# A change to a kernel

A Trainium2 kernel in raw Bass. Each change is traced through the code before it is run; then its result is given, and at the end why.

## The inputs

From the reference program:

~~~python
D_MODEL = 1024
BATCH = 1
SEQ = 256
DEPTH = 2
N_DENSE = (DEPTH + 1) // 2
N_MOE = DEPTH // 2
MLA_HEADS = 8
MLA_NOPE = 64
MLA_ROPE = 32
MLA_QK = MLA_NOPE + MLA_ROPE
MLA_V = 64
MLA_Q_RANK = D_MODEL // 4
MLA_KV_RANK = D_MODEL // 4
ROPE_BASE = 10000.0
Q_BLOCK = 128
GLA_HEADS = 4
GLA_DK = 64
GLA_DV = 128
GLA_GATE_RANK = 16
GLA_TAU = 16.0
GLA_CHUNK = 16
POOL_WINDOWS = (2, 4, 8, 16)
POOL_GROUP = 128
POOL_WIDTH = 4 * POOL_GROUP
N_BRANCH = 3
BRANCH_WIDTH = 512
D_FF = 2816
N_EXPERTS = 8
TOP_K = 2
D_EXPERT = 1408
EPS = 1e-6
IN_SPLITS = (MLA_Q_RANK, MLA_KV_RANK, MLA_ROPE,
             GLA_HEADS * GLA_DK, GLA_HEADS * GLA_DK, GLA_HEADS * GLA_DV, GLA_GATE_RANK, GLA_HEADS * GLA_DV,
             POOL_WIDTH, N_BRANCH * D_MODEL)
D_IN = sum(IN_SPLITS)
kernel_name = 'hybrid_mla_gla_pool_gated_moe'
_drawn_inputs = setup_inputs
def setup_inputs(seed: int = 0) -> dict:
    key = jax.random.key(seed)
    ks = jax.random.split(key, 32)
    f32 = jnp.float32
    def w(k, shape, fan_in):
        return jax.random.normal(k, shape, f32) * fan_in ** -0.5
    def gain(k, shape):
        return 1.0 + 0.05 * jax.random.normal(k, shape, f32)
    x = jax.random.normal(ks[0], (BATCH, SEQ, D_MODEL), f32)
    offset = jax.random.randint(ks[1], (BATCH, 1), 0, 1024, dtype=jnp.int32)
    positions = jnp.arange(SEQ, dtype=jnp.int32)[None, :] + offset
    return {
        'x': x,
        'positions': positions,
        'g_mix': gain(ks[2], (DEPTH, D_MODEL)),
        'w_in': w(ks[3], (DEPTH, D_MODEL, D_IN), D_MODEL),
        'g_cq': gain(ks[4], (DEPTH, MLA_Q_RANK)),
        'w_uq': w(ks[5], (DEPTH, MLA_Q_RANK, MLA_HEADS * MLA_QK), MLA_Q_RANK),
        'g_ckv': gain(ks[6], (DEPTH, MLA_KV_RANK)),
        'w_ukv': w(ks[7], (DEPTH, MLA_KV_RANK, MLA_HEADS * (MLA_NOPE + MLA_V)), MLA_KV_RANK),
        'g_qk_q': gain(ks[8], (DEPTH, MLA_QK)),
        'g_qk_k': gain(ks[9], (DEPTH, MLA_QK)),
        'w_gla_gate_up': w(ks[10], (DEPTH, GLA_GATE_RANK, GLA_HEADS * GLA_DK), GLA_GATE_RANK),
        'b_gla_gate': 0.1 * jax.random.normal(ks[11], (DEPTH, GLA_HEADS * GLA_DK), f32),
        'g_gla_out': gain(ks[12], (DEPTH, GLA_DV)),
        'w_pool': w(ks[13], (DEPTH, len(POOL_WINDOWS), POOL_GROUP, POOL_GROUP), POOL_GROUP),
        'pool_scale': gain(ks[14], (DEPTH, POOL_WIDTH)),
        'w_branch': w(ks[15], (DEPTH, N_BRANCH, BRANCH_WIDTH, D_MODEL), BRANCH_WIDTH),
        'w_out': w(ks[16], (DEPTH, D_MODEL, D_MODEL), D_MODEL),
        'g_ffn': gain(ks[17], (DEPTH, D_MODEL)),
        'w_ffn_gate': w(ks[18], (N_DENSE, D_MODEL, D_FF), D_MODEL),
        'w_ffn_up': w(ks[19], (N_DENSE, D_MODEL, D_FF), D_MODEL),
        'w_ffn_down': w(ks[20], (N_DENSE, D_FF, D_MODEL), D_FF),
        'w_router': w(ks[21], (N_MOE, D_MODEL, N_EXPERTS), D_MODEL),
        'w_exp_gate': w(ks[22], (N_MOE, N_EXPERTS, D_MODEL, D_EXPERT), D_MODEL),
        'w_exp_up': w(ks[23], (N_MOE, N_EXPERTS, D_MODEL, D_EXPERT), D_MODEL),
        'w_exp_down': w(ks[24], (N_MOE, N_EXPERTS, D_EXPERT, D_MODEL), D_EXPERT),
    }
def setup_inputs(seed=0):
    import zlib
    import numpy as np
    out = dict(_drawn_inputs(seed))
    spreads = {}
    factors = {'g_cq': 3.548, 'g_ckv': 2.795, 'g_qk_q': 4.46, 'g_qk_k': 4.525}
    for name, (base, spread) in spreads.items():
        noise = np.random.default_rng([zlib.crc32(name.encode()), seed]).standard_normal(out[name].shape)
        drawn = base * np.exp(spread * noise) if base else spread * noise
        out[name] = __import__('jax').numpy.asarray(drawn.astype(out[name].dtype))
    for name, factor in factors.items():
        out[name] = (out[name] * factor).astype(out[name].dtype)
    return out
~~~

## The kernel

This version passes the check below. Parts that the changes do not touch are left out, as marked.

~~~python
import concourse.bass as bass
from concourse import mybir
from contextlib import ExitStack
import numpy as np
D, T, DEPTH, P = 1024, 256, 2, 128
KD = D // P
TT = T // P
H, NOPE, ROPE, DV = 8, 64, 32, 64
QK = NOPE + ROPE
HALF = ROPE // 2
RANK = D // 4
KR = RANK // P
GH, GDK, GDV, GRANK, GC = 4, 64, 128, 16, 16
TAU = 16.0
LEVELS = 8
WINDOWS = (2, 4, 8, 16)
NG = len(WINDOWS)
# ... lines 18 to 31 left out
C_G = C_U + NG * P
# ... lines 33 to 47 left out
BATCH_AFTER = {j: k for k, j in enumerate((7, 8, 9, 10, 13, 14, 15, 16))}
# ... lines 49 to 73 left out
    for e in range(NE):
        for j in range(HALVES):
            for what, x in expert_after(e, j):
                if what == "scatter":
                    for c in (2 * x, 2 * x + 1):
                        take(("scatter", e, c), c % 2)
                elif what == "tr":
                    take(("tr", e, x), x % 2)
                elif what == "gather":
                    for part in range(2):
                        take(("gather", BATCH_IN[e], x, part), part)
    return where, count
AUX, AUX_USES = place_aux()
def aux_use(r, *key):
    bank, n = AUX[key]
    return bank, AUX_USES[bank] * r + n
SLOT, NSLOT = 3072, 4
GB = P * max(n for _, n in GROUPS)
MB = 256
PIECES = 4
PARAMS = [("g_mix", DEPTH * KD), ("g_ffn", DEPTH * KD), ("g_cq", DEPTH * KR), ("g_ckv", DEPTH * KR),
          ("b_gla_gate", DEPTH * 2), ("g_gla_out", DEPTH), ("pool_scale", DEPTH * NG),
          ("g_qk_q", DEPTH), ("g_qk_k", DEPTH)]
PCOL, NPAR = {}, 0
for _n, _k in PARAMS:
# ... lines 99 to 105 stand in the diff
W_IN = {"va": (C_GV, 256), "vb": (C_GV + 256, 272), "cq": (C_Q, 256), "ckv": (C_KV, 288), "gq": (C_GQ, 256), "gk": (C_GK, 256),
        "oga": (C_OG, 256), "ogb": (C_OG + 256, 256), "ua": (C_U, 256), "ub": (C_U + 256, 256)}
GATE_LOADS = [f"g{i}" for i in range(12)]
BRANCH_LOADS = [f"br{n}{hf}" for n in (0, 2, 1) for hf in range(2)]
OUT_LOADS = [f"out{m}" for m in (0, 2, 1, 3)]
SPLIT = list(W_IN) + GATE_LOADS + BRANCH_LOADS + OUT_LOADS
SPLIT_NO = {name: i for i, name in enumerate(SPLIT)}
READER = {**{x: x for x in W_IN}, "ckv": "ckv1", "vb": "lr", **{x: f"b{x[2]}{x[3]}1" for x in BRANCH_LOADS},
          "out2": "w01", "out3": "w11"}
PIECE_WORDS = {x: KD // PIECES * W_IN[x][1] if x in W_IN else 512 for x in SPLIT}
OPEN = [f"g{i}" for i in range(0, 12, 2)] + ["out0", "out1"]
USED = [PIECES if x in OPEN else PIECES - 1 for x in SPLIT]
FIRST_ZEROS, MORE_ZEROS = 13, 5
assert len(UNIT_LOADS) % NSLOT == 0
def filled(segment, s):
    mixer, per = len(range(s, NL, NSLOT)), len(UNIT_LOADS) // NSLOT
    return [0, mixer, mixer + NDENSE * per, 2 * mixer + NDENSE * per][segment]
NB = 6
QUADS = [f"{a}{hf}" for a in range(TT) for hf in range(2)]
MIX_USES = (["hm00", "hm01", "va", "hm10", "hm11", "vb", "lr", "cq", "ckv0", "ckv1", "gq", "lt0", "lt1", "gk"]
# ... lines 126 to 134 stand in the diff
USES = [(L, u) for L in range(DEPTH) for u in MIX_USES]
USES[5:5] = [(-1, "par")]
def place_uses():
    where, count, ends, turn = {}, [0] * NB, [], 0
    for L, name in USES:
        b, turn = turn, (turn + 1) % NB
        where[(L, name)] = (b, count[b])
        count[b] += 1
        if name == MIX_USES[-1]:
            ends.append(list(count))
    return where, ends
USE, MIX_END = place_uses()
def hybrid_trunk(nc, A, out):
    F32, F32R, I32, U32, BF16 = (mybir.dt.float32, mybir.dt.float32r, mybir.dt.int32, mybir.dt.uint32,
                                 mybir.dt.bfloat16)
    ALU, ACT, AX = mybir.AluOpType, mybir.ActivationFunctionType, mybir.AxisListType
    ADD, SUB, MUL, MAX, MIN = ALU.add, ALU.subtract, ALU.mult, ALU.max, ALU.min
    ctx = ExitStack()
    with ctx:
        def sb(name, shape, dt=F32):
            return ctx.enter_context(nc.sbuf_tensor(name, shape, dt))
        def over(*wanted):
            with ExitStack() as tmp:
                return [tmp.enter_context(nc.sbuf_tensor(name, shape, dt)) for name, shape, dt in wanted]
        sems = {}
        def sem(name):
            if name not in sems:
                sems[name] = ctx.enter_context(nc.semaphore(name))
            return sems[name]
        ring = sb("ring", [P, NSLOT, SLOT])
# ... lines 165 to 200 left out
        PADW = max(WINDOWS)
        u = sb("u", [P, NG, PADW + T])
        hid_hi, = over(("hid_hi", [P, FT, T], F32R))
        hdT_hi, hdT_lo, htok_hi = over(("hdT_hi", [P, FT, CAP], F32R), ("hdT_lo", [P, FT, CAP], F32R), ("htok_hi", [P, TT, D], F32R))
        _, yA_hi, yA_lo = over(("scr_low", [P, 2048], F32), ("yA_hi", [P, KB, T], F32R), ("yA_lo", [P, KB, T], F32R))
        scr = sb("scr", [P, 2 * FT * CAP + TT * D])
        pwa = scr[:, 0:NG * (PADW + T)].rearrange("p (g t) -> p g t", g=NG)
        pwb = scr[:, 2048:2048 + NG * (PADW + T)].rearrange("p (g t) -> p g t", g=NG)
# ... lines 209 to 212 left out
        _, yB_hi, yB_lo = over(("qk_low", [P, 2048], F32), ("yB_hi", [P, KB, T], F32R), ("yB_lo", [P, KB, T], F32R))
        y_parts = {0: (yA_hi, yA_lo), 2: (yB_hi, yB_lo), 1: (yA_hi, yA_lo)}
        psel, _, selT = over(("psel", [P, TT, NE, CAP], F32R), ("qk_mid", [P, 512], F32), ("selT", [P, NE, T], F32R))
# ... lines 216 to 232 left out
        lower = sb("lower", [P, LEVELS - 2, T], mybir.dt.uint8)
        winf = sb("winf", [P, NG, PADW])
# ... lines 235 to 241 left out
        cnt = scr[:, 0:PADW].bitcast(I32)
        sloti = scr[:, PADW:PADW + CAP].bitcast(I32)
# ... lines 244 to 251 left out
        def inv_rms(w, a=None):
            return rns[:, 2 * w:2 * w + 2] if a is None else rns[:, 2 * w + a:2 * w + a + 1]
# ... lines 254 to 260 left out
        rdiag = u[:, 0, PADW:PADW + T]
# ... lines 262 to 272 left out
        _, rt8, rf8, msel, wt, pos = (us[:, P + i * TT * NE:P + (i + 1) * TT * NE].rearrange("p (a e) -> p a e", a=TT)
                                       for i in range(6))
# ... lines 275 to 287 left out
        def level(L, v):
            return LEVELS * L + v
        def use(L, name):
            b, n = USE[(L, name)]
            return PS[:, b, :], sem(f"bank_full{b}"), sem(f"bank_free{b}"), n
# ... lines 293 to 328 left out
        def round_hi(act, u, j, kind, n):
# ... lines 330 to 335 left out
            act.activation(split_parts(u, j)[0], ring[:, i % NSLOT, w0:w0 + words], ACT.Copy)\
               .then_inc(sem(f"hi_ready{b}"), 1)
        def rest_lo(dve, u, j):
# ... lines 339 to 342 left out
            dve.tensor_tensor(lo, ring[:, (j // 2) % NSLOT, w0:w0 + words], hi.bitcast(F32), SUB).then_inc(sem(f"lo_ready{b}"), 1)
# ... lines 344 to 351 left out
        def piece_done(eng, L, name, p):
# ... lines 353 to 361 left out
            else:
                _, full, _, n = use(before, READER[last])
# ... lines 364 to 366 left out
        def piece_of(L, name, p):
            n = PIECE_WORDS[name]
            s, _ = slot_of(L, name)
            return ring[:, s, p * n:(p + 1) * n], m_hi[:, p, 0:n], m_lo[:, p, 0:n]
        block = ctx.enter_context(nc.Block())
        @block.sync
        def _(sp):
# ... lines 374 to 378 left out
            def mixer_read(L, name):
# ... lines 380 to 382 left out
                _, full, _, n = use(L, LAST_USE[name])
# ... lines 384 to 386 left out
            def mixer_load(L, name):
                s, _ = slot_of(L, name)
                i = LOADS.index(name)
                if i == NSLOT - 1 and L == 0:
                    sp.wait_ge(use(-1, "par")[1], 1)
# ... lines 392 to 395 left out
                def put(src, cols, first=0):
                    kk = src.shape[0] // P
                    dst = ring[:, s, first:first + kk * cols].rearrange("p (k c) -> p k c", k=kk)
                    sp.dma_start(dst, kp(src)).then_inc(sem(f"slot_full{s}"), 16)
                if name == "va" and L == 0:
                    c0, cn = W_IN[name]
                    half = KD // 2 * cn
                    sp.dma_start(ring[:, s, 0:half].rearrange("p (k c) -> p k c", k=KD // 2), kp(w_in[L, 0:D // 2, c0:c0 + cn]))\
# ... lines 404 to 412 left out
                elif name == "pool":
                    dst = ring[:, s, 0:NG * P].rearrange("p (g c) -> p g c", g=NG)
# ... lines 415 to 424 left out
            def unit_loads(kind, wg, wu, wd, x, uo):
                wg, wu, wd = wg[x], wu[x], wd[x]
                for i, name in enumerate(UNIT_LOADS):
# ... lines 428 to 435 left out
                    if name[0] == "D":
                        src = wd[g0 * P:(g0 + gn) * P, :].rearrange("(k p) c -> p k c", p=P)
                        dst = ring[:, s, 0:gn * D].rearrange("p (k c) -> p k c", k=gn)
                    else:
                        w = wg if name[0] == "G" else wu
                        src = w[:, g0 * P:(g0 + gn) * P].rearrange("(k p) c -> p k c", p=P)
                        dst = ring[:, s, 0:KD * gn * P].rearrange("p (k c) -> p k c", k=KD)
                    sp.dma_start(dst, src).then_inc(sem(f"slot_full{s}"), 16)
            for i, name in enumerate(LOADS):
# ... lines 445 to 447 left out
                if i == 2:
# ... lines 449 to 451 left out
                    for x, g in enumerate(("g_qk_q", "g_qk_k")):
# ... lines 453 to 468 left out
            def store(passes):
                for i, c in enumerate(COLUMN_ORDER):
# ... lines 471 to 484 left out
        def _(pe):
            def begin(L, name):
                bank, full, free, n = use(L, name)
                if n >= 1:
                    pe.wait_ge(free, n)
                return bank, full
            def weights(L, name):
                s, r = slot_of(L, name)
                pe.wait_ge(sem(f"slot_full{s}"), 16 * r)
                return s
            def wslot(s, kk, cols):
                return ring[:, s, 0:kk * cols].rearrange("p (k c) -> p k c", k=kk)
            def evacuated(L, name):
                _, _, free, n = use(L, name)
                pe.wait_ge(free, n + 1)
            def turn_h(L, which, a, c):
                w = 2 * L + (which == "hf")
                bank, full = begin(L, f"{which}{a}{c}")
# ... lines 503 to 521 left out
            def by_pieces(L, name, groups, x_hi=h_hi, x_lo=h_lo, k0=0, total=KD, ahead={}, opening={}):
                cols = W_IN[name][1] if name in W_IN else 512
                per = PIECE_WORDS[name] // cols
                for p in range(PIECES):
# ... lines 526 to 530 left out
                    for g, (full, dsts) in enumerate(groups):
                        if p == 0 and g in opening:
                            opening[g]()
                        for x, (dst, c0, m, a) in enumerate(dsts):
                            for k in range(per):
                                kt = k0 + p * per + k
                                w = slice(c0, c0 + m)
                                t = slice(0, T) if a is None else slice(a * P, (a + 1) * P)
                                whi, wlo, xhi, xlo = hi[:, k, w], lo[:, k, w], x_hi[:, kt, t], x_lo[:, kt, t]
                                for y, (ww, xx) in enumerate(((whi, xhi), (whi, xlo), (wlo, xhi))):
                                    l, r = (ww, xx) if a is None else (xx, ww)
# ... lines 542 to 546 left out
            def token_after_token(L, name, dsts, fulls, x_hi=h_hi, x_lo=h_lo, k0=0, total=KD, between={}, source=None):
                cols = W_IN[name][1] if name in W_IN else 512
                per = PIECE_WORDS[name] // cols
                for a in range(TT):
                    for p in range(PIECES):
# ... lines 552 to 557 left out
                        for k in range(per):
# ... lines 559 to 562 left out
                            for y, (xx, ww) in enumerate(((x_hi, hi), (x_lo, hi), (x_hi, lo))):
                                mm = pe.matmul(dsts[a], xx[:, kt, t], ww[:, k, :],
                                               start=(kt == 0 and y == 0 and (a == 0 or fulls[0] is not None)),
# ... lines 566 to 568 left out
                    if a == 0 and fulls[0] is not None:
                        mm.then_inc(fulls[0], 1)
            def pair(L, name):
                bank, full = begin(L, name)
                by_pieces(L, name, [(full, [(bank[:, j * T:(j + 1) * T], j * P, P, None) for j in range(2)])])
            def by_tokens(L, name):
                bank, full = begin(L, name)
# ... lines 576 to 584 left out
            def parameters():
                pe.wait_ge(sem("params_in"), 16 * len(PARAMS))
                bank, full = begin(-1, "par")
                pe.transpose(bank[:, 0:NPAR], ring[0:NPAR, NSLOT - 1, 0:P], ident[0:NPAR, 0:NPAR]).then_inc(full, 1)
            def mixer(L):
# ... lines 590 to 592 left out
                bank, full = begin(L, "va")
# ... lines 594 to 598 left out
                bank, full = begin(L, "lr")
# ... lines 600 to 603 left out
                for a in range(TT):
                    bank, full = begin(L, f"ckv{a}")
# ... lines 606 to 608 left out
                for g in range(2):
                    bank, full = begin(L, f"lt{g}")
# ... lines 611 to 618 left out
                def from_latent(g, name, cols, w):
                    for x in QUADS:
                        a, hf = int(x[0]), int(x[1])
                        bank, full = begin(L, f"{name}{x}")
# ... lines 623 to 626 left out
                s = weights(L, "uq")
# ... lines 628 to 630 left out
                s = weights(L, "ukv")
# ... lines 632 to 634 left out
                bank, full = begin(L, "z")
# ... lines 636 to 641 left out
                def heads(name, src, ready):
                    for x in QUADS:
                        a, hf = int(x[0]), int(x[1])
                        bank, full = begin(L, f"{name}{x}")
                        pe.wait_ge(sem(ready), L + 1)
                        for i in range(4):
                            mm = pe.transpose(bank[0:QK, i * P:(i + 1) * P], src[:, a, 4 * hf + i, :], ident[:, :])
                        mm.then_inc(full, 1)
                heads("tq", qt, "q_turned")
                pair(L, "ua")
                heads("tk", kt_, "k_scaled")
                pair(L, "ub")
                def gate(i, ahead={}):
                    groups = []
                    if i == 0:
                        pe.wait_ge(sem("rnb_set"), 2 * L + 1)
                    for a in range(TT):
                        groups.append((sem(f"gate_full{a}"), [(PS[:, 6 + a, :], 0, 512, a)]))
                    def free(a):
                        pe.wait_ge(sem(f"gate_free{a}"), gate_no(L, i))
                    opening = {a: lambda a=a: free(a) for a in range(TT)} if i % 2 == 0 and gate_no(L, i) else {}
                    by_pieces(L, f"g{i}", groups, k0=i % 2 * 4, ahead=ahead, opening=opening)
                def scores(h):
                    bank, full = begin(L, f"s{h}")
# ... lines 666 to 669 left out
                def turn(h):
                    bank, full = begin(L, f"pt{h}")
# ... lines 672 to 675 left out
                def values(i):
                    bank, full = begin(L, f"o{i}")
                    for j in range(2):
                        h = 2 * i + j
                        evacuated(L, f"pt{h}")
                        o = bank[j * DV:(j + 1) * DV, 0:T]
                        pe.matmul(o, vt[:, 0, h * DV:(h + 1) * DV], PT[:, j, 0:T], start=True, stop=False)
                        mm = pe.matmul(o[:, P:T], vt[:, 1, h * DV:(h + 1) * DV], PT[:, j, T:3 * P], start=False, stop=True)
                    mm.then_inc(full, 1)
                def near(v):
# ... lines 686 to 690 left out
                    banks = [begin(L, f"v{v}c{c}") for c in range(2)]
                    x = qkd[:, v % 2, :]
                    for d in range(2):
                        for a in range(1 if v == LEVELS else TT):
                            for c, (bank, full) in enumerate(banks):
# ... lines 696 to 701 left out
                                elif v == LEVELS:
                                    mm = pe.matmul(bank[:, d * P:(d + 1) * P], x[rows, tok], x[rows, d * T + P:(d + 1) * T],
                                                   start=True, stop=True)
                                else:
                                    o, half = (2 * d + a) * 64, P if v < LEVELS - 1 else 64
# ... lines 707 to 709 left out
                                if d == 1 and a == (0 if v == LEVELS else TT - 1):
                                    mm.then_inc(full, 1)
                def within():
                    evacuated(L, f"v{LEVELS}c0")
                    evacuated(L, f"v{LEVELS}c1")
                    for a in range(TT):
                        bank, full = begin(L, f"go{a}")
                        for h in range(GH):
                            d, c = divmod(h, 2)
                            o = bank[:, h * GDV:(h + 1) * GDV]
                            values = [gvt[:, i, h * GDV:(h + 1) * GDV] for i in range(TT)]
                            if a:
                                pe.matmul(o, attn_far[:, c, d * P:(d + 1) * P], values[0], start=True, stop=False)
                            mm = pe.matmul(o, attn[:, c, d * T + a * P:d * T + (a + 1) * P], values[a], start=(a == 0), stop=True)
                        mm.then_inc(full, 1)
                def turn_y():
                    for a in range(TT):
                        bank, full = begin(L, f"yt{a}")
                        pe.wait_ge(sem("yb_ready"), 2 * L + a + 1)
                        for h in range(GH):
                            mm = pe.transpose(bank[:, h * P:(h + 1) * P], y_tok[:, a, h, :], ident[:, :])
                        mm.then_inc(full, 1)
                gate(0)
                scores(0), scores(1)
                gate(1)
                turn(0), turn(1)
                scores(2), scores(3)
                gate(2)
                values(0)
                turn(2), turn(3)
                scores(4), scores(5)
                gate(3)
                values(1)
                turn(4), turn(5)
                scores(6), scores(7)
# ... lines 745 to 759 stand in the diff
                gate(6)
                near(2), near(3)
                gate(7)
                near(4), near(5)
# ... lines 764 to 769 stand in the diff
                def branch(n, hf, ahead={}):
                    groups = []
                    for a in range(TT):
                        bank, full = begin(L, f"b{n}{hf}{a}")
                        groups.append((full, [(bank, 0, 512, a)]))
                    pe.wait_ge(sem("y_lo_ready"), (NBR + 1) * L + {0: 1, 2: 2, 1: 4}[n])
                    by_pieces(L, f"br{n}{hf}", groups, *y_parts[n], total=KB, ahead=ahead)
                def turn_merged(hf, tokens=range(TT)):
                    for a in tokens:
                        bank, full = begin(L, f"mt{hf}{a}")
                        pe.wait_ge(sem("merged"), 4 * L + 2 * hf + a + 1)
                        for i in range(4):
                            mm = pe.transpose(bank[:, i * P:(i + 1) * P],
                                              merged[:, a, (4 * hf + i) * P:(4 * hf + i + 1) * P], ident[:, :])
                        mm.then_inc(full, 1)
                def out_part(m, opened, ahead={}):
                    kh, c = divmod(m, 2)
                    if m == 3:
                        token_after_token(L, "out3", [b for b, _ in opened], [f for _, f in opened], mg_hi, mg_lo, 4,
                                          between={} if L < DEPTH - 1 else {
                                              (1, 1): [lambda: turn_h(L, "hf", 0, 1), lambda: logits(0, 0)],
                                              (1, 2): [lambda: logits(0, 1)], (1, 3): [lambda: logits(1, 0)]})
                    else:
                        by_pieces(L, f"out{m}", [(f, [(b, 0, 512, a)]) for a, (b, f) in enumerate(opened)], mg_hi, mg_lo, 4 * kh,
                                  ahead=ahead)
                def turn_first_half():
# ... lines 796 to 802 left out
                w0 = [begin(L, f"w0{a}") for a in range(TT)]
# ... lines 804 to 807 left out
                w1 = [begin(L, f"w1{a}") for a in range(TT)]
# ... lines 809 to 920 left out
            def first_gather(r, pair, tokens):
                e0, ne = BATCHES[0]
                n = ne * CAP
                for part, rows in enumerate((htok_hi, htok_lo)):
# ... lines 925 to 943 left out
            def gather(r, batch, k):
                e0, ne = BATCHES[batch]
                for part, rows in enumerate((htok_hi, htok_lo)):
# ... lines 947 to 998 left out
            def expert(r, e, n):
# ... lines 1000 to 1003 left out
                def last_down(r, n, j0):
                    g0, gn = GROUPS[-1]
                    both = [parts(expert_unit(n), j) for j in (j0, j0 + 1)]
                    for c in range(2):
                        for y, (hi, lo) in enumerate(both):
# ... lines 1009 to 1023 left out
                for batch, (e0, _) in enumerate(BATCHES):
# ... lines 1025 to 1093 left out
        def _(pool):
            step = Chain(pool, sem("pool_step"))
            pool.memset(zb[:], 0.0).then_inc(sem("zeros_ready"), 1)
            pool.memset(ring[:, NSLOT - 1, 0:P], 0.0).then_inc(sem("rows_clear"), 1)
            for t, v in ((ident, 0.0), (ones, 1.0), (eps, EPS)):
                pool.memset(t[:], v).then_inc(sem("pool_step"), 1)
# ... lines 1100 to 1106 left out
                pool.memset(t[:], v).then_inc(sem("pool_step"), 1)
# ... lines 1108 to 1114 left out
            select(maskc[:, 0:P], [[-1, P]], 0, 1, NEG)
            select(maskc[:, 2 * P:3 * P], [[-1, P]], 0, 1, NEG)
            for v in range(1, LEVELS - 1):
                r = 1 << (v - 1)
                x = qkd[:, 0, (v - 1) * 64:v * 64]
                x3 = x.rearrange("p (m r) -> p m r", r=r)
                select(x3, [[-2 * r, 64 // r], [0, r]], 0, 1, 0.0)
                select(x3, [[2 * r, 64 // r], [0, r]], r - 1, -1, 0.0)
                step(pool.tensor_copy(lower[:, v - 1, :].rearrange("p (n m) -> p n m", m=64),
                                      x.unsqueeze(1).broadcast_to([P, 4, 64])))
            pool.iota(cnt[:, :], pattern=[[1, PADW]], base=1, channel_multiplier=0).then_inc(sem("iotas"), 1)
            pool.iota(sloti[:, :], pattern=[[1, CAP]], base=0, channel_multiplier=0).then_inc(sem("iotas"), 1)
            for L in range(DEPTH):
                for x in ("gq", "gk"):
                    _, _, free, n = use(L, x)
                    pool.wait_ge(free, n + 1)
                def decayed(v):
                    pool.wait_ge(sem("upper_exp"), level(L, v))
                    if v > 2:
                        _, f, _, n = use(L, f"v{v - 2}c1")
                        pool.wait_ge(f, n + 1)
                    x, w = halves(qkd[:, v % 2, :], v), halves(wexp[:, v % 2, :], v)
                    q_, k_ = (halves(y[:, :, :].rearrange("p d t -> p (d t)"), v) for y in (gq, gk))
                    if v > 1:
                        pool.wait_ge(sem("lower_exp"), (LEVELS - 1) * L + v - 1)
# ... lines 1140 to 1165 stand in the diff
            pool.affine_select(out=tri, in_=tri, compare_op=ALU.is_ge, fill=0.0, base=-1, pattern=[[1, P]],
                               channel_multiplier=-1).then_inc(sem("tri_ready"), 1)
        @block.scalar
        def _(act):
            rows = ring[:, NSLOT - 1, 0:P]
            act.dma_start(gain, A["g_mix"][0:1, :].broadcast_to([P, D])).then_inc(sem("gain_in"), 16)
            act.wait_ge(sem("rows_clear"), 1)
            for name, n in PARAMS:
                r0 = PCOL[name]
                wide = QK if name in ("g_qk_q", "g_qk_k") else P
                src = A[name] if wide == QK else A[name].rearrange("l (k p) -> (l k) p", p=P)
                act.dma_start(rows[r0:r0 + n, 0:wide], src).then_inc(sem("params_in"), 16)
            act.dma_start(wgu[:, :, :], A["w_gla_gate_up"].rearrange("l r c -> r l c")).then_inc(sem("gu_in"), 16)
            act.dma_start(wr[:, :, :], A["w_router"][0].rearrange("(k p) e -> p k e", p=P)).then_inc(sem("router_in"), 16)
            def full(L, name):
                bank, f, free, n = use(L, name)
                act.wait_ge(f, n + 1)
                return bank, free
            def freed(L, name):
                _, _, free, n = use(L, name)
                act.wait_ge(free, n + 1)
            def pcol(name, i=0, rows=P):
                return par[0:rows, PCOL[name] + i:PCOL[name] + i + 1]
            def two(ap):
                return ap.rearrange("p (a t) -> p a t", a=2)
# ... lines 1191 to 1227 left out
            def mixer(L):
# ... lines 1229 to 1310 left out
                split(L, "ua", FIRST)
                out_gate(1)
                split(L, "ua", LAST)
# ... lines 1314 to 1324 left out
                split(L, "ub"), split(L, "g0")
# ... lines 1326 to 1332 left out
                def lower_exp(v):
                    act.wait_ge(sem("to_end"), (LEVELS - 1) * L + v - 1)
# ... lines 1335 to 1337 left out
                def gate(i, v=0):
                    following = f"g{i + 1}" if i < 11 else "br00"
                    split(L, following, [0, 1])
                    if v:
                        upper_exp(v), lower_exp(v)
                    split(L, following, [2])
                    if i == 1:
                        _, f, _, n = use(L, "tk11")
                        act.wait_ge(f, n + 1)
                    if i % 2:
                        for a in range(TT):
                            act.wait_ge(sem(f"gate_full{a}"), gate_no(L, i) + 1)
                            act.activation(gates[:, i // 2, a, :], PS[:, 6 + a, :], ACT.Tanh, scale=half_inv(L, a))\
                               .then_inc(sem(f"gate_free{a}"), 1)
                    split(L, following, LAST)
                def y_high(n):
                    if n == 2:
                        freed(L, "pl1")
                    act.activation(y_parts[n][0][:, :, :], ys[:, n * KB:(n + 1) * KB, :], ACT.Copy)\
                       .then_inc(sem("y_hi_ready"), 1)
                def yt_high(a):
                    if a == 0:
                        _, f, _, c = use(L, "b011")
# ... lines 1361 to 1369 left out
                def exps(h):
                    for a in range(TT):
                        if a == 0:
                            act.wait_ge(sem("nb_ready"), H * L + h + 1)
                        else:
                            freed(L, f"s{h}")
                        w = slice(0, P) if a == 0 else slice(P, 3 * P)
                        ins = act.activation(Pr[:, h % 3, w], Pr[:, h % 3, w], ACT.Exp, bias=nbs[:, h % 2, a:a + 1],
                                             scale=-1.0, accum_out=sums[:, h % 2, a:a + 1])
                    ins.then_inc(sem("exp_done"), 1)
                def turned(h):
                    bank, free = full(L, f"pt{h}")
                    if h >= 2:
                        _, f, _, n = use(L, f"o{(h - 2) // 2}")
                        act.wait_ge(f, n + 1)
                    act.activation(PT[:, h % 2, :], bank[:, 0:3 * P], ACT.Copy).then_inc(free, 1)
                def values(i):
                    bank, free = full(L, f"o{i}")
                    act.activation(ys[:, i, :], bank[:, 0:T], ACT.Copy).then_inc(free, 1)
                def pool_out(i):
                    bank, free = full(L, f"pl{i}")
                    for j in range(2):
                        ins = act.activation(ys[:, 2 * KB + 2 * i + j, :], bank[:, j * T:(j + 1) * T], ACT.Copy,
                                             scale=pcol("pool_scale", L * NG + 2 * i + j))
                    ins.then_inc(free, 1)
# ... lines 1395 to 1402 stand in the diff
                       .then_inc(sem("gsq_ready"), 1)
                y_high(2)
                gate(11)
                act.wait_ge(sem("go_sums"), L + 1)
                act.activation(rg[:, :, :], rg[:, :, :], ACT.Sqrt, bias=eps[:, 2:3], scale=4.0 / GDV).then_inc(sem("go_roots"), 1)
                split(L, "br01")
                split(L, "br20")
                split(L, "br21")
                yt_high(0), yt_high(1)
                split(L, "br10"), split(L, "br11")
                split(L, "out0", [0, 1])
                merged_high(0), merged_high(1)
                load_gain(w + 1)
                split(L, "out0", [2, 3])
                split(L, "out2", [0, 1])
                merged_high(2), merged_high(3)
                split(L, "out2", [2, 3])
                split(L, "out1")
                split(L, "out3", FIRST)
                high(w + 1, 0, 0), high(w + 1, 1, 0)
                if L == DEPTH - 1:
                    round_hi(act, (L, 0), 0, L, 0)
                split(L, "out3", LAST)
                if L == DEPTH - 1:
                    token_high(0, 0), token_high(1, 0)
# ... lines 1428 to 1476 left out
            def rows_out(n, r=None):
                if r is None:
                    wait_used(act, expert_unit(n), HALVES - 1)
                for c in range(2):
                    if r is not None and c == 0:
                        act.wait_ge(sem("first_columns"), r + 1)
                    elif r is not None:
# ... lines 1484 to 1541 left out
        def _(dve):
            step = Chain(dve, sem("dve_step"))
            def full(L, name):
                bank, f, free, n = use(L, name)
                dve.wait_ge(f, n + 1)
                return bank, free
            def freed(L, name):
                _, _, free, n = use(L, name)
# ... lines 1550 to 1554 left out
            def tables():
# ... lines 1556 to 1566 left out
                for j, shift in ((1, 0.25), (2, 0.0)):
                    step(dve.tensor_scalar(angk, ang[:, 0, :], 1 / TWO_PI, shift, MUL, ADD))
                    step(dve.tensor_scalar(angk, angk, magic, magic, ADD, SUB))
                    step(dve.scalar_tensor_tensor(ang[:, j, :], angk, -c1, ang[:, 0, :], MUL, ADD))
                    step(dve.scalar_tensor_tensor(ang[:, j, :], angk, -c2, ang[:, j, :], MUL, ADD))
                    step(dve.scalar_tensor_tensor(ang[:, j, :], angk, -c3, ang[:, j, :], MUL, ADD))
                    if shift:
                        step(dve.tensor_scalar(ang[:, j, :], ang[:, j, :], np.pi / 2, None, ADD))
# ... lines 1575 to 1579 left out
                for g, w in enumerate(WINDOWS):
                    step(dve.tensor_scalar(winf[:, g, :], cnt[:, :], float(w), 1.0 / w, MIN, MUL))
                dve.reciprocal(winf[:, :, :], winf[:, :, :]).then_inc(sem("windows"), 1)
                step(dve.tensor_copy(slots[:, :], sloti[:, :]))
                step(dve.tensor_scalar(slots[:, :], slots[:, :], BIG, None, ADD))
# ... lines 1585 to 1609 left out
            def turn_rope(x, tmp, by_cos, by_sin, last):
# ... lines 1611 to 1615 left out
                last(dve.tensor_tensor(x, x, tmp, ADD))
# ... lines 1617 to 1622 left out
            def low(w, a, c):
# ... lines 1624 to 1626 left out
                dve.tensor_tensor(h_lo[y], bank.rearrange("p (k t) -> p k t", t=P), h_hi[y].bitcast(F32), SUB).then_inc(free, 1)
            def token_low(a, c):
                d = slice(c * 512, (c + 1) * 512)
                dve.wait_ge(sem("htok_hi_ready"), norm_block(0, 0, 0) + a + 2 * c + 1)
                dve.tensor_tensor(htok_lo[:, a, d], xn[:, a, d], htok_hi[:, a, d].bitcast(F32), SUB).then_inc(sem("htok_lo_ready"), 1)
# ... lines 1632 to 1646 left out
            def split(L, name, pieces=range(PIECES)):
                for p in pieces:
                    dve.wait_ge(sem("m_hi_ready"), piece_no(L, name, p) + 1)
                    raw, hi, lo = piece_of(L, name, p)
                    dve.tensor_tensor(lo, raw, hi.bitcast(F32), SUB).then_inc(sem("m_lo_ready"), 1)
            FIRST, LAST = range(PIECES - 1), [PIECES - 1]
            def mixer(L):
# ... lines 1654 to 1659 left out
                def x_dense(a, c):
                    x = x_tok[:, a, c * 512:(c + 1) * 512]
                    dve.scalar_tensor_tensor(x, PS[:, 4 + 2 * a + c, :], inv_rms(w - 1, a), x, MUL, ADD).then_inc(sem("x_dense"), 1)
# ... lines 1663 to 1701 left out
                def out_gate(i):
# ... lines 1703 to 1705 left out
                    dve.scalar_tensor_tensor(y, th[:, :, :], 1.0, two(bank), ADD, MUL).then_inc(free, 1)
# ... lines 1707 to 1709 left out
                for a in range(TT):
                    freed(L, f"q{a}1")
                    dve.tensor_reduce(rq16[:, a * H:(a + 1) * H], sqs[a].rearrange("p (h c) -> p h c", h=H), AX.X, ADD)\
# ... lines 1713 to 1722 left out
                for a in range(TT):
                    dve.wait_ge(sem("kv_read"), 4 * L + 2 * a + 2)
                    step(dve.tensor_reduce(rk16[:, a * H:(a + 1) * H], sqs[a][:, 0:H * NOPE].rearrange("p (h c) -> p h c", h=H),
                                           AX.X, ADD))
                dve.tensor_tensor(rk16.rearrange("p (a h) -> p a h", a=TT), rk16.rearrange("p (a h) -> p a h", a=TT),
                                  sskr.unsqueeze(2).broadcast_to([P, TT, H]), ADD).then_inc(sem("k_sums"), 1)
                split(L, "ua", FIRST)
# ... lines 1730 to 1744 left out
                split(L, "ua", LAST)
                bank, free = full(L, "z")
                for d in range(2):
                    ins = dve.tensor_scalar(ztmp[:, d, :], bank[:, d * T:(d + 1) * T], pcol("b_gla_gate", 2 * L + d), None, ADD)
# ... lines 1749 to 1752 left out
                step(dve.scalar_tensor_tensor(ztmp[:, 0:2, :], ztmp[:, 0:2, :], 0.0, ztmp[:, 2:4, :], MIN, SUB))
                dve.tensor_scalar(cum[:, :, :], ztmp[:, 0:2, :], 1.0 / TAU, None, MUL).then_inc(sem("cum_ready"), 1)
                dve.wait_ge(sem("cum_ready"), level(L, 1))
                def longer(v):
# ... lines 1757 to 1759 left out
                    dve.tensor_tensor(x[:, :, 1, :], x[:, :, 1, :], ends, ADD).then_inc(sem("cum_ready"), 1)
                    dve.wait_ge(sem("cum_ready"), level(L, v + 1))
                def to_end(v):
# ... lines 1763 to 1766 left out
                    dve.tensor_tensor(halves(wexp[:, v % 2, :], v)[:, :, 0, :], ends, x[:, :, 0, :], SUB)\
                       .then_inc(sem("to_end"), 1)
                def pool_in(i, name):
                    bank, free = full(L, name)
                    dve.tensor_tensor(u[:, 2 * i:2 * i + 2, PADW:PADW + T], two(bank), every(rnb[:, :], 2), MUL).then_inc(free, 1)
                split(L, "ub", FIRST)
                pool_in(0, "ua")
# ... lines 1774 to 1784 left out
                split(L, "ub", LAST)
                split(L, "g0")
                pool_in(1, "ub")
                longer(1), to_end(2)
                split(L, "g1", FIRST)
                def masked(h):
                    bank, free = full(L, f"s{h}")
                    if h >= 3:
                        _, f, _, n = use(L, f"pt{h - 3}")
                        dve.wait_ge(f, n + 1)
                    for a, w in ((0, slice(0, P)), (1, slice(P, 3 * P))):
                        dve.tensor_tensor_reduce(Pr[:, h % 3, w], bank[:, w], maskc[:, w], rqs[:, a * H + h:a * H + h + 1], -NEG,
                                                 ADD, MIN, nbs[:, h % 2, a:a + 1]).then_inc(free if a else sem("nb_ready"), 1)
# ... lines 1798 to 1811 left out
                def near(v):
                    if v == 0:
                        dve.wait_ge(sem("attn_clear"), L + 1)
                    for c in range(2):
                        bank, free = full(L, f"v{v}c{c}")
                        if 0 < v < LEVELS:
# ... lines 1818 to 1822 left out
                        elif v < LEVELS - 1:
# ... lines 1824 to 1827 left out
                        elif v == LEVELS - 1:
# ... lines 1829 to 1833 left out
                def y_low(n):
                    i = (0, 2).index(n)
                    dve.wait_ge(sem("y_hi_ready"), 2 * L + i + 1)
                    hi, lo = y_parts[n]
                    dve.tensor_tensor(lo[:, :, :], ys[:, n * KB:(n + 1) * KB, :], hi[:, :, :].bitcast(F32), SUB)\
# ... lines 1839 to 1863 left out
                def go_sum(a):
                    dve.wait_ge(sem("gsq_ready"), 2 * L + a + 1)
                    ins = dve.tensor_reduce(rg[:, a, :], gsq[:, a, :, :], AX.X, ADD)
# ... lines 1867 to 1882 left out
                def yt_low(a):
# ... lines 1884 to 1886 left out
                    dve.scalar_tensor_tensor(lo, bank.rearrange("p (h t) -> p h t", t=P), pcol("g_gla_out", L),
                                             hi.bitcast(F32), MUL, SUB).then_inc(free, 1)
                    freed(L, f"yt{a}")
                    dve.engine_nop().then_inc(sem("y_lo_ready"), 1)
                def gated(n, m):
# ... lines 1892 to 1895 left out
                    dve.scalar_tensor_tensor(dst, g, 1.0, bank, ADD, MUL).then_inc(free, 1)
                def merge(n, m):
# ... lines 1898 to 1901 left out
                    ins = dve.tensor_tensor(dst, dst, g, ADD)
# ... lines 1903 to 1906 left out
                def merged_low(m):
# ... lines 1908 to 1911 left out
                    dve.tensor_tensor(mg_lo[y], bank.rearrange("p (k t) -> p k t", t=P), mg_hi[y].bitcast(F32), SUB).then_inc(free, 1)
# ... lines 1913 to 1925 left out
                def x_plus(c, a):
                    bank, free = full(L, f"w{c}{a}")
                    x = x_tok[:, a, c * 512:(c + 1) * 512]
                    dve.scalar_tensor_tensor(x, bank, 0.5, x, MUL, ADD).then_inc(free, 1)
# ... lines 1930 to 1971 left out
            def dense(u, first=False):
                def gate_up(g):
# ... lines 1974 to 1993 left out
                    dve.tensor_tensor(hid_lo[:, g0:g0 + gn, :], hidf[:, 0:gn, :], hid_hi[:, g0:g0 + gn, :].bitcast(F32), SUB)\
# ... lines 1995 to 2000 left out
            def chosen(a):
# ... lines 2002 to 2008 left out
                dve.tensor_tensor(msel[:, a, :], m12[:, a, 0, :], m12[:, a, 1, :], ADD).then_inc(sem("msel_ready"), 1)
                dve.wait_ge(sem("msel_ready"), a + 1)
            def placed(a):
                dve.wait_ge(sem("rank_full"), a + 1)
                step(dve.scalar_tensor_tensor(pos[:, a, :], PS[:, LOGIT_BANKS[0], (a + 1) * NE:(a + 2) * NE], BIG, msel[:, a, :],
                                              ADD, MUL))
# ... lines 2015 to 2037 left out
            def rows_out(n, columns=range(2)):
                for c in columns:
                    w = slice(c * 512, (c + 1) * 512)
                    dve.wait_ge(sem("ye_hi_ready"), 2 * n + c + 1)
                    dve.tensor_tensor(ye_lo[0:CAP, w], PS[0:CAP, 6 + c, :], ye_hi[0:CAP, w].bitcast(F32), SUB)\
                       .then_inc(sem("ye_lo_ready"), 1)
            def added(r, e, part):
                for c in (2 * part, 2 * part + 1):
# ... lines 2046 to 2049 left out
                    dve.scalar_tensor_tensor(x, PS[:, 4 + b, :], wt[:, a, e - 1:e], x, MUL, ADD).then_inc(sem(f"aux_free{b}"), 1)
            def expert(r, e, n):
                for j in range(HALVES + 1):
# ... lines 2053 to 2058 left out
                    for what, g in rest_after(e, j - ESPLIT):
# ... lines 2060 to 2064 left out
                        elif what == "tr":
# ... lines 2066 to 2068 left out
                            dve.tensor_tensor(hdT_lo[:, g0:g0 + gn, :],
                                              PS[:, 4 + b, 0:gn * CAP].rearrange("p (k c) -> p k c", k=gn),
                                              hdT_hi[:, g0:g0 + gn, :].bitcast(F32), SUB).then_inc(sem(f"aux_free{b}"), 1)
# ... lines 2072 to 2077 left out
            def scales(r):
                dve.wait_ge(sem("rsl_full"), r + 1)
                dve.tensor_reduce(rsl[0:CAP, :], PS[0:CAP, 6, 0:2 * NE].rearrange("p (e s) -> p e s", s=2), AX.X, ADD)\
# ... lines 2081 to 2085 left out
            def most_rows():
                step(dve.tensor_tensor(rsm[:, 0:2], rt8[:, :, 1], rt8[:, :, 0], SUB))
# ... lines 2088 to 2090 left out
                dve.tensor_tensor(rsp[:, :, 1], inv_rms(2 * DEPTH - 1), rsp[:, :, 0].bitcast(F32), SUB).then_inc(sem("rsp_ready"), 1)
            def weigh():
                dve.wait_ge(sem("top_exp"), 1)
                step(dve.tensor_scalar(rsm[:, 4:6], rsm[:, 2:4], 1.0, None, ADD))
# ... lines 2095 to 2098 left out
                for a in range(TT):
                    step(dve.tensor_scalar(wt[:, a, :], m12[:, a, 1, :], rsm[:, 6 + a:7 + a], None, MUL))
                    step(dve.scalar_tensor_tensor(wt[:, a, :], m12[:, a, 0, :], rsm[:, 4 + a:5 + a], wt[:, a, :], MUL, ADD))
                dve.wait_ge(sem("totals_read"), 1)
                step(dve.tensor_scalar(rsm[:, 9:10], rsm[:, 8:9], float(CAP), 1.0, ALU.is_gt, ADD))
                for r in range(2, PASSES):
                    step(dve.scalar_tensor_tensor(rsm[:, 9:10], rsm[:, 8:9], float(r * CAP), rsm[:, 9:10], ALU.is_gt, ADD))
                dve.tensor_copy(npi[:, :], rsm[:, 9:10]).then_inc(sem("passes_known"), 1)
            def one_pass(r):
# ... lines 2108 to 2123 left out
                dve.tensor_scalar(pos[:, :, :], pos[:, :, :], float(CAP), None, SUB).then_inc(sem("pos_step"), 1)
# ... lines 2125 to 2127 left out
            def last_added(r, i):
# ... lines 2129 to 2131 left out
                dve.scalar_tensor_tensor(x, PS[:, i, :], wt[:, a, NE - 1:NE], x, MUL, ADD).then_inc(sem("sum_done"), 1)
# ... lines 2133 to 2149 left out
        self.eng, self.sem, self.n = eng, sem, 0
# ... lines 2151 to 2174 left out
~~~

## The check

Each version is built for the chip and then run in the instruction-level simulator with its race detector on. The run must end, and the outputs must be finite and agree with the reference within bounds. A version can fail by a data race, a semaphore race, a deadlock, NaN or inf, wrong values, a read of memory that it has not written, or a refusal by the build. The simulator fills memory that was never written with NaN and refuses most reads of bytes that still belong to an earlier tile.

## Change 1, to the kernel above

~~~diff
--- before.py
+++ after.py
@@ -99,7 +99,7 @@
     PCOL[_n] = NPAR
     NPAR += _k
 LOADS = (["va", "vb", "cq", "ckv", "gq", "gk", "uq", "oga", "ukv", "ogb", "ua", "ub"]
-         + [f"g{i}" for i in range(5)] + ["pool"] + [f"g{i}" for i in range(5, 12)]
+         + [f"g{i}" for i in range(8)] + ["pool"] + [f"g{i}" for i in range(8, 12)]
          + ["br00", "br01", "br20", "br21", "br10", "br11"] + ["out0", "out2", "out1", "out3"])
 NL = len(LOADS)
 LAST_USE = {"uq": "q11", "ukv": "kv11", "pool": "pl1"}
@@ -126,9 +126,10 @@
             + [f"q{x}" for x in QUADS] + ["oga"] + [f"kv{x}" for x in QUADS] + ["ogb", "z"]
             + [f"tq{x}" for x in QUADS] + ["ua"] + [f"tk{x}" for x in QUADS] + ["ub"]
             + ["s0", "s1", "pt0", "pt1", "s2", "s3", "o0", "pt2", "pt3", "s4", "s5",
-               "o1", "pt4", "pt5", "s6", "s7", "o2", "pt6", "pt7", "pl0", "pl1"]
+               "o1", "pt4", "pt5", "s6", "s7", "o2", "pt6", "pt7"]
             + [f"v{v}c{c}" for v in (0, 1) for c in range(2)] + ["o3"]
-            + [f"v{v}c{c}" for v in range(2, LEVELS + 1) for c in range(2)] + ["go0", "go1"]
+            + [f"v{v}c{c}" for v in range(2, LEVELS) for c in range(2)] + ["pl0", "pl1"]
+            + [f"v{LEVELS}c{c}" for c in range(2)] + ["go0", "go1"]
             + [f"b0{hf}{a}" for hf in range(2) for a in range(2)] + ["b200", "b201", "yt0", "yt1", "b210", "b211"]
             + ["b100", "b101", "b110", "b111", "mt00", "mt01", "w00", "w01", "mt10", "mt11", "w10", "w11",
                "hf00", "hf10", "hf01", "hf11"])
@@ -745,15 +746,6 @@
                 gate(4)
                 values(2)
                 turn(6), turn(7)
-                s = weights(L, "pool")
-                pe.wait_ge(sem("pooled"), NG * (L + 1))
-                for i in range(2):
-                    bank, full = begin(L, f"pl{i}")
-                    for j in range(2):
-                        g = 2 * i + j
-                        mm = pe.matmul(bank[:, j * T:(j + 1) * T], ring[:, s, g * P:(g + 1) * P], u[:, g, PADW:PADW + T],
-                                       start=True, stop=True)
-                    mm.then_inc(full, 1)
                 gate(5)
                 near(0), near(1)
                 values(3)
@@ -764,6 +756,15 @@
                 gate(8)
                 near(6), near(7)
                 gate(9)
+                s = weights(L, "pool")
+                pe.wait_ge(sem("pooled"), NG * (L + 1))
+                for i in range(2):
+                    bank, full = begin(L, f"pl{i}")
+                    for j in range(2):
+                        g = 2 * i + j
+                        mm = pe.matmul(bank[:, j * T:(j + 1) * T], ring[:, s, g * P:(g + 1) * P], u[:, g, PADW:PADW + T],
+                                       start=True, stop=True)
+                    mm.then_inc(full, 1)
                 gate(10, {1: lambda: near(8)})
                 within()
                 gate(11)
@@ -1140,26 +1141,25 @@
                         pool.tensor_tensor(x[:, :, 0, :], k_[:, :, 0, :], w[:, :, 0, :], MUL).then_inc(sem("keys_decayed"), 1)
                     pool.tensor_tensor(x[:, :, 1, :], q_[:, :, 1, :], w[:, :, 1, :], MUL).then_inc(sem("qkd_ready"), 1)
                 decayed(1), decayed(2)
-                for x in ("ua", "ub"):
-                    _, _, free, n = use(L, x)
-                    pool.wait_ge(free, n + 1)
-                if L == 0:
-                    pool.wait_ge(sem("windows"), 1)
-                W = PADW + T
-                step(pool.tensor_tensor(pwa[:, :, 1:W], u[:, :, 1:W], u[:, :, 0:W - 1], ADD))
-                step(pool.tensor_tensor(pwb[:, 1:, 3:W], pwa[:, 1:, 3:W], pwa[:, 1:, 1:W - 2], ADD))
-                step(pool.tensor_tensor(pwa[:, 2:, 7:W], pwb[:, 2:, 7:W], pwb[:, 2:, 3:W - 4], ADD))
-                step(pool.tensor_tensor(pwb[:, 3, 15:W], pwa[:, 3, 15:W], pwa[:, 3, 7:W - 8], ADD))
-                for g, w in enumerate(WINDOWS):
-                    win = (pwa if g % 2 == 0 else pwb)[:, g, :]
-                    step(pool.tensor_tensor(win[:, PADW:2 * PADW], win[:, PADW:2 * PADW], winf[:, g, :], MUL))
-                    step(pool.tensor_scalar(win[:, PADW:W], win[:, PADW:W], 1.0 / w, None, MUL))
-                    pool.tensor_tensor(u[:, g, PADW:W], win[:, PADW:W], u[:, g, PADW:W], SUB).then_inc(sem("pooled"), 1)
                 _, f, _, n = use(L, "pt7")
                 pool.wait_ge(f, n + 1)
                 pool.memset(attn[:, :, :], 0.0).then_inc(sem("attn_clear"), 1)
+                W = PADW + T
+                def window(g):
+                    if L == 0:
+                        pool.wait_ge(sem("windows"), 1)
+                    a, b, r = pwa[:, g, :], pwb[:, g, :], 1
+                    src, win = u[:, g, :], a
+                    for _ in range(g + 1):
+                        step(pool.tensor_tensor(win[:, 2 * r - 1:W], src[:, 2 * r - 1:W], src[:, r - 1:W - r], ADD))
+                        src, win, r = win, (b if win is a else a), 2 * r
+                    step(pool.tensor_tensor(src[:, PADW:2 * PADW], src[:, PADW:2 * PADW], winf[:, g, :], MUL))
+                    step(pool.tensor_scalar(src[:, PADW:W], src[:, PADW:W], 1.0 / WINDOWS[g], None, MUL))
+                    pool.tensor_tensor(u[:, g, PADW:W], src[:, PADW:W], u[:, g, PADW:W], SUB).then_inc(sem("pooled"), 1)
                 for v in range(3, LEVELS + 1):
                     decayed(v)
+                    if v < 3 + NG:
+                        window(v - 3)
             _, f, _, n = use(DEPTH - 1, "pl1")
             pool.wait_ge(f, n + 1)
             step(pool.memset(tri, 1.0))
@@ -1395,8 +1395,8 @@
                 gate(0), exps(0), exps(1), upper_exp(2), lower_exp(2), gate(1), turned(0), turned(1), exps(2), exps(3)
                 gate(2), values(0), turned(2), turned(3), exps(4), exps(5), upper_exp(3), lower_exp(3)
                 gate(3), values(1), turned(4), turned(5), exps(6), exps(7), upper_exp(4), lower_exp(4)
-                gate(4), values(2), turned(6), turned(7), pool_out(0), pool_out(1), gate(5), values(3)
-                gate(6, 5), gate(7, 6), gate(8, 7), y_high(0), gate(9, 8), gate(10)
+                gate(4), values(2), turned(6), turned(7), gate(5), values(3)
+                gate(6, 5), gate(7, 6), gate(8, 7), gate(9, 8), pool_out(0), pool_out(1), y_high(0), gate(10)
                 for i in range(2):
                     bank, _ = full(L, f"go{i}")
                     act.activation(gsq[:, i, :, :], bank.rearrange("p (h c) -> p h c", h=GH), ACT.Square)\
~~~

### Trace

1. The diff, in order.
 - LOADS moves "pool" from index 17 to 20, behind g7; ring slots change.
 - MIX_USES moves pl0 and pl1 from behind pt7 to behind v7c1; PSUM banks and their full and free counts change.
 - PE drops the pool matmuls after turn(7) and issues the same ones after gate(9).
 - Pool drops the waits on "ua" and "ub" and the four-window block; `window(g)` runs after decayed(3) to decayed(6), in pwa, pwb, winf and u, with "pooled".
 - ACT moves pool_out(0), pool_out(1) and y_high(0) behind gate(9, 8).

2. Ring slots. NSLOT is 4 and ub has index 11, so g0 to g7 take 12 to 19, pool 20, g8 to g11 21 to 24, and br00 25. Pool lands in slot 0 behind g4 (16), and g11 takes slot 0 next. The printed tail of `mixer_read` waits for `use(L, LAST_USE[name])`, and "pool" maps to "pl1". Does g11's load wait on pl1 while pl1 needs a later load? PE issues pl1 after gate(9). The SP queue has loaded g8, g9 and g10 (indices 21 to 23) before it stops for g11. ACT splits g11 only inside gate(10), after pool_out. No cycle arises. SPLIT_NO and PIECE_WORDS do not contain "pool", so piece counts stay.

3. PSUM banks. The number of MIX_USES entries is unchanged, so the rotation of six ends where it did. Six entries before pl0 stands v5c0 (v5c0, v5c1, v6c0, v6c1, v7c0, v7c1), so pl0 reuses v5c0's bank and pl1 v5c1's. Then v8c0 follows v6c0, v8c1 follows v6c1, go0 follows v7c0, go1 v7c1, and b000 follows pl0. PE's begin order is near(6), near(7), pl0, pl1, near(8), go0, go1, which is the list's order, and o3 still falls after v1c1. `begin` waits `free >= n`, and each use gives one free: near by DVE, pl by ACT's `ins.then_inc(free, 1)`. Consecutive frees of one bank are separated by PE's wait, so no wait can be met by a wrong increment.

4. The removed waits. `window` reads u[:, g, 0:W], whose columns from PADW on are written by DVE's `pool_in`, whose `free` increments were waited on for "ua" and "ub". Does anything now order these? Pool waits for pt7 full first. The list after ua reads tk00, tk01, tk10, tk11, ub, s0, so s0 takes ua's bank. After ub come s0, s1, pt0, pt1, s2, s3, so s3 takes ub's bank. PE's `begin` for s0 and s3 waits for the frees of both pool_in calls, and pt7 comes later on PE, its full increment attached to its last transpose. The chain DVE free, PE wait, pt7 full, Pool wait covers both in each layer.

5. First-layer tables. cnt is scr[:, 0:16] and sloti starts at column 16; both sit under pwa. `pool.wait_ge(sem("windows"), 1)` remains for winf and cnt. DVE's copy out of sloti comes after the "windows" increment, but it is a step of the chain, and the chain through ua and pt7 comes later still. The ordering holds.

6. Window arithmetic. PADW is 16, T is 256, W is 272.
 - g=0: one trip, r=1: a[1:272] = u[1:272] + u[0:271].
 - g=1: then r=2: b[3:272] = a[3:272] + a[1:270].
 - g=3: r=4: a[7:272] = b[7:272] + b[3:268]; r=8: b[15:272] = a[15:272] + a[7:264].
 Every read begins at a column written by the previous trip, and shapes match (271, 269, 265, 257). The test `win is a` toggles properly: a, b, a, b. So even g ends in pwa and odd g in pwb, as before. The scale reads src[16:272], all written. All operands are fp32 SBUF, legal for GpSimd. Each stage before the final subtraction goes through `step`, whose Chain body is left out; elementwise work stays on its own partitions. "pooled" rises by four a layer, matching `NG * (L + 1)`.

7. Overlays. pwb is columns 2048 to 3135 of scr; yA_hi starts at column 2048. With KB of 4 (512 rows of a branch), yA_hi runs to 3071 and yA_lo from 3072. Could y_high(0) overwrite pwb while window(1) or window(3) reads it? ACT now calls pool_out(0) and pool_out(1) before y_high(0), each waits on a pl full, and PE issued pl only after pooled. The last Pool reads of pwb raise pooled, so y_high(0) is ordered; y_low(0) follows y_hi_ready.

8. The memset of attn used to follow the windows and now precedes them. If attn shared columns with pwa or pwb, the windows would destroy it. Its placement is left out. Its wait on pt7 fits storage holding Pr, and Pr was written by `masked` while the old windows could run unordered with it, so that storage would have raced earlier. The printed lines give no overlap.

9. Deadlock through Pool. decayed(6) waits for v4c1, then window(3) runs with no unmet wait, then decayed(7) waits for v5c1 and decayed(8) for v6c1. PE's near(6) and near(7) need decayed(6) and decayed(7), before pl. ACT's gate(9, 8) supplies the exponentials of level 8 before it waits on pl0, so near(8) can go on.

10. DVE's calls are unchanged, yet y_low(0) waits on the later y_high(0). A cycle would need y_low(0) ahead of to_end(8), which lower_exp(8) awaits, or of near(5), whose frees pl needs, or of the g9 split. That call order is left out. ACT's own split of g10 needs only PE's reading of g9, not DVE's g10 remainders, so y_low(0) standing before those would be harmless. The old y_high(0) already sat behind upper_exp(7) and lower_exp(7), so the remaining margin is one level; nothing printed places y_low(0) too early.

11. Later consumers. y_high(2) waits `freed(L, "pl1")`, behind pool_out on ACT itself. The final memset of tri waits pl1 full, now a later event, so it guards at least as much. Layer 1's pool_in rewrites u after layer 0's pl matmuls, which its bank chain orders.

12. Weighing. The riskiest new access is window's read of u without its own waits; the begin of s0 and s3 before pt7 closes it. The pwb overlay is closed by pool_out before y_high(0). The open point is the unseen place of y_low(0), a possible deadlock without printed support. The forecast is that the version passes.

Verdict before the run: it passes the check (chance of passing: 79 in 100).

### Result

The version passed the check. It also gave the right result on a Trainium2 chip.

## Why change 1 passed

A near version failed with a data race:

~~~text
RaceCondition: Single-core race (core 0)
WRITE(yA_hi) without proper synchronization with prior op READ(scr) which is Pool instruction #76, but this WRITE is only synchronized with Pool instructions through #73.
Prior Instruction I-11879 :  PL TensorTensor wait:S[pool_step]>=37 out=[dt.float32@scr_set+551:[[4160, 128], [1, 265]]] in=[dt.float32@scr_set+2599:[[4160, 128], [1, 265]], dt.float32@scr_set+2595:[[4160, 128], [1, 265]]] op=AluOpType.add  update:S[pool_step]++1
Current Instruction I-12422 : ACT Activation out=[dt.float32r@yA_hi_set:[[1024, 128], [1, 1024]]] in=[dt.float32@ys_set:[[3072, 128], [1, 1024]], 0, 1, 0] func=ActivationFunctionType.Copy  update:S[y_hi_ready]++1
~~~

From that version to this one:

~~~diff
--- before.py
+++ after.py
@@ -1397,5 +1397,5 @@
                 gate(3), values(1), turned(4), turned(5), exps(6), exps(7), upper_exp(4), lower_exp(4)
                 gate(4), values(2), turned(6), turned(7), gate(5), values(3)
-                gate(6, 5), gate(7, 6), gate(8, 7), y_high(0), gate(9, 8), pool_out(0), pool_out(1), gate(10)
+                gate(6, 5), gate(7, 6), gate(8, 7), gate(9, 8), pool_out(0), pool_out(1), y_high(0), gate(10)
                 for i in range(2):
                     bank, _ = full(L, f"go{i}")
~~~

The place most easily broken is the storage that `pwb` shares with `yA_hi`. `pwb` is `scr` columns 2048 to 3135, and `yA_hi` lies behind 2048 words of `scr_low`, so it covers columns 2048 to 3071. The change moves the windows behind `decayed(3)` to `decayed(6)`, so Pool uses `pwb` until much later, while `y_high(0)` on ACT overwrites it.

The near version differs only in calling `y_high(0)` before `gate(9, 8), pool_out(0), pool_out(1)`. Its message names the pair. The Pool read at `scr_set+2599` and `+2595`, writing `+551`, is `window(2)` with r = 4: 2048 + 544 + 7, 2048 + 544 + 3 and 544 + 7. The ACT write to `yA_hi` was synchronized only through Pool #73; the read is #76.

In the passing order, `full(L, "pl0")` in `pool_out(0)` comes first on ACT. PE raises that after `pe.wait_ge(sem("pooled"), NG * (L + 1))`, and the fourth `pooled` of a layer comes from the end of `window(3)`, after `window(2)` in Pool's `step` chain. ACT's write is then ordered after every `pwb` read. The rule comes from the message: a write needs synchronization with the earlier read of the same bytes.

The trace in hindsight. The forecast was right. Step 7 decided it: `pool_out` before `y_high(0)`, through pl full and `pooled`. Its words "while window(1) or window(3) reads it" are incomplete: `window(2)` reads `pwb` too, on its r = 4 trip, and that is the read which raced in the near version. The closing argument covers it all the same.

The recounts in steps 2, 3, 4 and 6 hold: pool at load 20 in slot 0, pl0 on v5c0's bank, s0 and s3 on the banks of ua and ub, lengths 271, 269, 265 and 257.

Step 8 (where `attn` lies), step 9 (near's waits) and step 10 (where `y_low(0)` stands) rested on left-out lines. The pass settles the deadlock doubt, and shows no harmful `attn` overlap in the runs made.

To carry over. When a producer's scratch work is moved later, list every trip that reads the scratch, intermediate ones included, and check that whichever engine next overwrites those bytes under another name first waits on something that follows the last read.
